# A change to a kernel

A Trainium2 kernel in raw Bass. Each change is traced through the code before it is run; then its result is given, and at the end why.

## The inputs

From the reference program:

~~~python
D_MODEL = 1024
BATCH = 1
SEQ = 256
DEPTH = 1
DEC_BATCH = 8
DEC_SEQ = 1
PAST_LEN = 2048
PAGE_SIZE = 128
N_META = 16
H_A = 4
DK_A = 128
DV_A = 128
D_A_K = H_A * DK_A
D_A_V = H_A * DV_A
H_B = 4
DK_B = 128
DV_B = 128
D_B_K = H_B * DK_B
D_B_V = H_B * DV_B
CONV_W = 4
D_CONV = 2 * D_B_K + D_B_V
CHUNK = 64
D_IN = 2 * D_A_K + 2 * D_A_V + D_CONV + 2 * H_B + D_B_V + 2 * D_MODEL
N_EXPERTS = 32
TOP_K = 4
D_FF = D_MODEL
SWIGLU_LIMIT = 7.0
SWIGLU_ALPHA = 1.702
MOE_BLOCK = 128
RMS_EPS = 1e-6
L2_EPS = 1e-6
kernel_name = "hgrn2_gdn_parallel_moe_step"
~~~

The reference program's inputs, by name, type and shape:

~~~text
x_prompt: float32 [1, 256, 1024]
x_sample: float32 [8, 1, 1024]
state_hgrn: float32 [1, 8, 4, 128, 128]
state_gdn: float32 [1, 8, 4, 128, 128]
state_conv: float32 [1, 8, 3, 1536]
meta_tokens: float32 [16, 1024]
lb_param: float32 [2, 512]
norm_mix: float32 [1, 1024]
w_in: float32 [1, 1024, 6152]
conv_w: float32 [1, 4, 1536]
a_log: float32 [1, 4]
dt_bias: float32 [1, 4]
hgrn_norm_w: float32 [1, 128]
gdn_norm_w: float32 [1, 128]
w_oa: float32 [1, 512, 1024]
w_ob: float32 [1, 512, 1024]
w_out: float32 [1, 1024, 1024]
norm_ffn: float32 [1, 1024]
w_router: float32 [1, 1024, 32]
b_router: float32 [1, 32]
w_gu: float32 [1, 32, 1024, 2048]
b_gu: float32 [1, 32, 2048]
w_down: float32 [1, 32, 1024, 1024]
b_down: float32 [1, 32, 1024]
norm_final: float32 [1024]
~~~

## The kernel

This version passes the check below. Parts that the changes do not touch are left out, as marked.

~~~python
import concourse.bass as bass
from concourse import mybir
from contextlib import ExitStack
F32 = mybir.dt.float32
BF16 = mybir.dt.bfloat16
I32 = mybir.dt.int32
U32 = mybir.dt.uint32
ALU = mybir.AluOpType
ACT = mybir.ActivationFunctionType
AX = mybir.AxisListType
RMS_EPS = 1e-6
L2_EPS = 1e-6
# ... lines 13 to 15 left out
def hybrid_decoder_step(nc, x_prompt, x_sample, state_hgrn, state_gdn, state_conv, meta_tokens, lb_param,
# ... lines 17 to 20 left out
    _, SEQ, D = x_prompt.shape
    NS = x_sample.shape[0]
    NM = meta_tokens.shape[0]
    _, _, H, DK, DV = state_hgrn.shape
# ... lines 25 to 34 left out
    TQ = T - SA
    TP = 96
    NI = T // TP
    C = 32
# ... lines 39 to 44 left out
    NBX = NE + (TQ * TOP_K) // CAP
# ... lines 46 to 61 left out
    LAST_BANKS = (5, 0, 3)
# ... lines 63 to 65 left out
    ROWS = (128, 128, NS)
    TILES = (2, 0, 1)
    TOK = (0, 128, 256)
    SMALL = 792
    DOWN0 = 16
    COMB0 = 26
    AHEAD = 4
# ... lines 73 to 75 left out
    with ctx:
# ... lines 77 to 85 left out
        x_tok = sb("x_tok", [128, NI, D])
# ... lines 87 to 89 left out
        ident = sb("ident", [128, 128])
# ... lines 91 to 94 left out
        diag = sb("diag", [128, C])
# ... lines 96 to 99 left out
        epsb = sb("epsb", [128, 1])
# ... lines 101 to 108 left out
        def wk(at, n, parts=128):
# ... lines 110 to 126 left out
        xh = wk(0, NI * D).rearrange("p (i d) -> p i d", i=NI)
# ... lines 128 to 133 left out
        b_f32 = projf[0:3 * NE, 0:3 * D]
        hid_g, hid_u, hid_s, hid = (projf[:, 512 * j:512 * j + 512] for j in range(4))
        hidT = projf[:, 2048:2560].rearrange("p (c t) -> p c t", c=4)
        y_out = projf[:, 2560:3072]
        hidT_last = projf[:, 11904:12416].rearrange("p (c t) -> p c t", c=4)
        share_last = projf[:, 13520:13520 + TQ]
# ... lines 140 to 143 left out
        share = projf[:, 13312:13312 + TQ // 2].bitcast(BF16)
        ident_bf = projf[:, 13456:13520].bitcast(BF16)
        y_parts = [a.bitcast(BF16) for a in (projf[:, 12832:13088], featf[:, 512:768], featf[:, 768:1024])]
# ... lines 147 to 150 left out
        sel_gu = projf[0:3 * NE, 12752:12752 + CAP // 2].bitcast(BF16)
        sel_dn = projf[0:3 * NE, 12784:12784 + CAP // 2].bitcast(BF16)
        nfin_b = featf[:, 1024:1024 + D]
        x2h = projf[:, 0:NI * D].rearrange("p (i d) -> p i d", i=NI)
# ... lines 155 to 160 stand in the diff
        held5 = featf[:, 512:2560]
        spA, spB = (wide[:, 2, 512 * j:512 * j + 512].rearrange("p (h v) -> p h v", h=H) for j in range(2))
        cv = [wk(3072 + 1536 * g, HT) for g in range(3)]
        g_tri = wk(0, NI * H * TP, TP).rearrange("p (i h t) -> p i h t", i=NI, h=H)
# ... lines 165 to 172 left out
        at = [0]
# ... lines 174 to 188 left out
        ss, rstd = small(NI), small(NI)
# ... lines 190 to 201 left out
        b3 = rsmall(3 * D // 2, parts=3 * NE).bitcast(BF16)
# ... lines 203 to 230 left out
        ps = ctx.enter_context(nc.psum_tensor("ps", [128, 8, 512], F32))
        psf = ps[:].rearrange("p b n -> p (b n)")
        bank = lambda j: ps[:, j, :]
        pair_dram = dram("pair_dram", [NP, C, C])
        inv_dram = dram("inv_dram", [NP, C, C])
        sg = {name: sem(name) for name in """
# ... lines 237 to 250 left out
            woa_in wob_in wout_in wout2_in wout_lo_used merged_ready oab_done mix_done x2_ready
            x2_summed x2_normed x2_high x2_rest x2_mid x2_low x2_turned xTa_ready xTb_ready lg_done sel_made route_in x2_root bias_in nfin_in
            route_consts top_exp rank_done cnt_done
            hot_built rows_picked rows_taken y_rest y_mid y_split hots_built share_turned
# ... lines 255 to 261 stand in the diff
        for owner, names in (("vector_mark", """
                eps_ready prm_ready lb_diff ab_copied ab_taken buf_taken g_pre g_ready conv_packed a_fg a_diff w_rt_ready G_taken lt_diff a_kdiff stA_diag kA_ready PT_ready MT_ready stA_packed qdec_ready kB_taken vB_taken inv_ready stB_packed stB_delta stB_diag top_diff nb_ready
                """), ("tensor_mark", """
                prm_turned ab_rows_done ab_done buf_turned vA_turned bcast_done conv_turned scA_done scB_done beta_done kA_turned kB_turned vB_turned wT_done stB_kS
# ... lines 266 to 285 left out
            def tell(self, ins, name, n=1):
                own, count = mark[name] if name in mark else (sg[name], n)
                ins.then_inc(own, 1)
                self.eng.wait_ge(own, count)
        block = ctx.enter_context(nc.Block())
        @block.sync
        def _(sp):
            sp.dma_start(x_tok[:, 0, :], x_prompt[0, 0:128, :]).then_inc(sg["x_in0"], 16)
            sp.dma_start(x_tok[:, 1, :], x_prompt[0, 128:256, :]).then_inc(sg["x_in1"], 16)
            sp.dma_start(x_tok[0:NS, 2, :], x_sample[:, 0, :]).then_inc(sg["x_in2"], 16)
            sp.dma_start(x_tok[S0:SA, 2, :], meta_tokens).then_inc(sg["x_in2"], 16)
            sp.dma_start(x_tok[SA:SE, 2, :], x_sample[:, 0, :]).then_inc(sg["x_in2"], 16)
# ... lines 298 to 345 left out
            for p in range(3):
                sp.dma_start(b_f32[NE * p:NE * p + NE, 0:2 * D], b_gu[0]).then_inc(sg["bias_in"], 16)
                sp.dma_start(b_f32[NE * p:NE * p + NE, 2 * D:3 * D], b_down[0]).then_inc(sg["bias_in"], 16)
# ... lines 349 to 353 left out
            sp.dma_start(br_b, b_router.to_broadcast([128, NE])).then_inc(sg["route_in"], 16)
# ... lines 355 to 429 left out
            nb = sp.value_load(nbi[0:1, 0:1], min_val=NE, max_val=NBX)
            for name, before in half_in[:6]:
                sp.sem_inc(sg[name], 16 * (NE - 1) - before)
            with sp.Fori(NE - 1, nb) as b:
# ... lines 434 to 446 left out
            e = expert(nb - 1)
# ... lines 448 to 456 left out
            sp.wait_ge(sg["prompt_stored"], 32)
            sp.wait_ge(sg["f_ready"], 2)
            sp.dma_start(y_prompt[0, 0:128, :], x_tok[:, 0, :]).then_inc(sg["out_stored"], 16)
            sp.wait_ge(sg["f_ready"], 3)
# ... lines 461 to 469 stand in the diff
            gp = nc.gpsimd
            def masked(out, pattern, base, mult, op=ALU.is_ge, fill=0.0):
                L(gp.affine_select(out=out, in_=out, compare_op=op, fill=fill, base=base, pattern=pattern,
                                   channel_multiplier=mult))
            L(gp.memset(ident[:], 0.0))
            masked(ident[:], [[-1, 128]], 0, 1, ALU.not_equal, 1.0)
            gp.sem_inc(sg["consts"], 1)
            L(gp.memset(w_ab[:, :, 2 * H:C], 0.0))
            L(gp.memset(ones[:], 1.0))
            L(gp.memset(tri, 1.0))
            masked(tri, [[C, NCC], [1, C]], 0, -1)
            masked(tri, [[-C, NCC], [0, C]], 0, 1)
            L(gp.memset(diag[:], 0.0))
            L(gp.memset(lead[:], 1.0))
            for m, base in ((causal, 0), (strict, -1)):
                L(gp.memset(m[:], 1.0))
                for h in range(H):
                    masked(m[C * h:C * h + C], [[1, C]], base, -1)
            for h in range(H):
                masked(diag[C * h:C * h + C], [[-1, C]], 0, 1, ALU.not_equal, 1.0)
                masked(lead[C * h:C * h + C], [[0, 1]], -S0, 1)
                masked(lead[C * h:C * h + C], [[0, 1]], SA - 1, -1)
            for g0, g1, n in ((Q_, F_, SA), (F_, G_, S0), (G_, QB_, SA), (QB_, Z_, S0), (Z_, NFT, SA)):
                L(gp.memset(proj[:, g0:g1, 0:n], 0.0))
# ... lines 494 to 499 stand in the diff
                             pattern=[[1, C], [-1, C]], channel_multiplier=0).then_inc(mark["pairX_one"][0], 1)
            pool.wait_ge(sg["stA_in"], 16)
            pool.wait_ge(*mark["a_fg"])
            for b in range(NS):
                L(gp.tensor_tensor(st4[:, b], st4[:, b], smf[:, :, b:b + 1].to_broadcast([128, H, DV]), ALU.mult))
            gp.sem_inc(mark["stA_decayed"][0], 1)
# ... lines 506 to 508 left out
            gp.tensor_tensor(flat4(G_), flat4(G_), flat4(F_), ALU.mult).then_inc(sg["silu_done"], 1)
            pool.wait_ge(sg["n_sig"], 2)
            gp.tensor_tensor(flat4(Z_), flat4(Z_), W1, ALU.mult).then_inc(sg["silu_done"], 1)
            pool.wait_ge(sg["stB_in"], 16)
            pool.wait_ge(sg["G_exps"], 2)
            for b in range(NS):
                L(gp.tensor_tensor(st4[:, b], st4[:, b], sbeg[:, :, b:b + 1].to_broadcast([128, H, DV]), ALU.mult))
            gp.sem_inc(mark["stB_decayed"][0], 1)
# ... lines 517 to 519 left out
            iot = lambda out, pattern, base, mult: L(gp.iota(out, pattern=pattern, base=base, channel_multiplier=mult,
                                                             allow_small_or_imprecise_dtypes=True))
            L(gp.memset(lower, -1.0))
            for q in range(2):
                masked(lower[:, q:q + 1], [[0, 1]], -NE * (q + 1), 1)
            gp.sem_inc(sg["route_consts"], 1)
# ... lines 526 to 531 left out
            L(gp.memset(eh3, 0.0))
            for q in range(3):
                masked(eh3[:, 0:NE], [[-1, NE]], -NE * q, 1, ALU.not_equal, 1.0)
            L(gp.memset(triT, 1.0))
# ... lines 536 to 538 left out
            L(gp.tensor_copy(ident_bf, ident[:]))
            pool.wait_ge(sg["prompt_stored"], 32)
            for a in (rank, gate, lg, selm, m8):
                L(gp.memset(a, 0.0))
            gp.sem_inc(sg["route_consts"], 1)
            L.tell(gp.memset(projf[:, 10368:10880], 0.0), "parts_zero")
            def pick(out, b, name):
                gp.tensor_copy(out, eh3[:, bass.ds(b, 1)].to_broadcast([3 * NE, CAP])).then_inc(sg[name], 1)
# ... lines 547 to 550 left out
            L.tell(gp.tensor_tensor(smp_x2h, smp_x2h, smp_parts[C:C + NS, :], ALU.subtract), "x2_rest", 2)
            pool.wait_ge(sg["x2_high"], 3)
            L.tell(gp.tensor_tensor(x2h[:, 1, :], x2h[:, 1, :], x2_parts[1][:, 0, :], ALU.subtract), "x2_rest", 3)
            pool.wait_ge(sg["x2_mid"], 2)
            L.tell(gp.tensor_tensor(smp_parts[2 * C:2 * C + NS, :], smp_x2h, smp_mid, ALU.subtract), "x2_low", 2)
            pool.wait_ge(sg["x2_mid"], 3)
            L.tell(gp.tensor_tensor(x2_parts[1][:, 2, :], x2h[:, 1, :], x2_parts[1][:, 1, :], ALU.subtract), "x2_low", 3)
            pick(sel_dn, 0, "sel_dn_ready")
            gp.sem_inc(sg["sel_dn_ready"], AHEAD)
            pool.wait_ge(sg["gate_clipped"], AHEAD + 1)
            pick(sel_gu, 1, "sel_gu_ready")
            pool.wait_ge(*mark["nb_ready"])
            nb = pool.value_load(nbi[0:1, 0:1], min_val=NE, max_val=NBX)
            with pool.Fori(1, nb) as b:
# ... lines 565 to 567 left out
                pool.wait_ge(sg["gate_clipped"], AHEAD + b + 1)
# ... lines 569 to 571 left out
        def _(pe):
# ... lines 573 to 576 left out
            tr(bank(0)[:, 0:74], prm_rows[0:74, :], ident[0:74, 0:74]).then_inc(mark["prm_turned"][0], 1)
            for i in range(NI):
                r = X_ROWS[i]
                pe.wait_ge(sg["x_normed"], i + 1)
                for k in range(KT):
                    last = tr(bank(2 + 2 * i + k // 4)[:, r * (k % 4):r * (k % 4) + r], xh[0:r, i, 128 * k:128 * k + 128],
                              ident[0:r, 0:r])
# ... lines 584 to 734 left out
            def turnA(j):
# ... lines 736 to 738 left out
                tr(bank(5)[:, 0:128], o_sb, ident[:]).then_inc(sg["oA_turned"], 1)
# ... lines 740 to 783 left out
            def turnB(j):
# ... lines 785 to 789 left out
                tr(bank(6)[:, 0:128], o_sb, ident[:]).then_inc(sg["oB_turned"], 1)
# ... lines 791 to 876 left out
            def turn_samples():
                pe.wait_ge(sg["x2_ready"], 1)
                for k in range(KT):
                    last = tr(bank(2)[:, NS * k:NS * k + NS], x_tok[0:NS, 2, 128 * k:128 * k + 128], ident[0:NS, 0:NS])
                last.then_inc(sg["x2_turned"], 1)
            LOGIT_BANK = (6, 0, 2)
            def logits(p, k0=0, k1=KT):
                i = TILES[p]
                r = ROWS[i]
                if p == 0:
                    pe.wait_ge(*mark["w_rt_ready"])
                for k in range(k0, k1):
# ... lines 889 to 892 left out
                    last = mm(bank(LOGIT_BANK[i])[0:r, 0:NE], xnT[:, k, TOK[i]:TOK[i] + r], w_rt[:, k, :],
# ... lines 894 to 896 left out
            def count_ranks(p):
                pe.wait_ge(sg["sel_made"], p + 1)
                i = TILES[p]
                r = ROWS[i]
                out = bank(7)[0:r, NE * i:NE * i + NE]
                last = mm(out, triT[0:r, 0:r], selm[0:r, i, :], start=True, stop=p == 0)
                for o in range(p):
                    ro = ROWS[TILES[o]]
# ... lines 905 to 946 left out
            for i in range(NI):
                r = ROWS[i]
# ... lines 949 to 965 left out
            def turn_rows(b):
                pe.wait_ge(sg["rows_taken"], b + 1)
                pe.sem_inc(sg["wait_passed"], 1)
                for c in range(4):
                    last = tr(turned[:, c, :], xg[:, 256 * (c // 2) + c % 2:256 * (c // 2) + 256:2], ident[:])
                last.then_inc(sg["xg_turned"], 1)
            def turn_share(b):
                pe.wait_ge(sg["hots_built"], AHEAD + b + 1)
                for i in range(NI):
                    r = ROWS[i]
                    mm(bank(7)[:, TOK[i]:TOK[i] + r], hots[:, i, :], ident_bf[:, 0:r], start=True, stop=True)
# ... lines 977 to 1012 stand in the diff
                for c in range(4):
                    last = tr(hid_T[:, c, :], hid[:, c::4], ident[:])
                last.then_inc(sg["hid_turned"], 1)
            def gate_up(b, count01, spared=False, late=False, turn=False, share_of=None, next_rows=True, add_of=None, held=False):
# ... lines 1017 to 1022 left out
                for k in range(KT):
# ... lines 1024 to 1049 left out
                    if add_of is not None and k >= 5:
                        if k == 5:
                            pe.wait_ge(sg["y_split"], AHEAD + add_of + 1)
                        combine(6 * add_of + COMB0, k - 5)
            def down(b, add_at=(0, 2, 4), turns=False, h=hidT, spared=False, y=4, late=False):
                pe.wait_ge(sg["sel_dn_ready"], AHEAD + b + 1)
                if y == 4:
                    pe.wait_ge(sg["y_ready"], AHEAD + b + 1)
                for j in range(2):
                    mm(bank(y)[64 * j:64 * j + 64, :], sel_dn, b3[:, 2048 + 512 * j:2560 + 512 * j], start=True, stop=False)
                pe.wait_ge(sg["hidT_ready"], AHEAD + b + 1)
                for k in range(KT):
# ... lines 1062 to 1080 left out
                    if k in add_at:
                        if k == add_at[0]:
                            pe.wait_ge(sg["y_split"], AHEAD + b)
                        combine(6 * b + COMB0 - 6, add_at.index(k))
# ... lines 1085 to 1090 left out
            for name in ("share_turned", "hid_turned"):
                pe.sem_inc(sg[name], AHEAD)
            pe.sem_inc(sg["gu_used"], GU0)
            pe.sem_inc(sg["down_used"], DOWN0)
            pe.sem_inc(sg["comb_taken"], COMB0)
            pe.wait_ge(sg["hot_built"], 2)
            pe.wait_ge(sg["x2_normed"], NI)
            for j in range(2):
                last = mm(bank(2)[64 * j:64 * j + 64, :], hot_f32, x2h[:, 1, 512 * j:512 * j + 512], start=False, stop=True)
# ... lines 1100 to 1109 left out
            nb = pe.value_load(nbi[0:1, 0:1], min_val=NE, max_val=NBX)
# ... lines 1111 to 1117 left out
            with pe.Fori(NE - 3, nb - 2) as b:
# ... lines 1119 to 1121 left out
            gate_up(nb - 1, 8 * NE + 16, late=True, turn=True, share_of=nb - 3, next_rows=False, add_of=nb - 3)
            down(nb - 2, (), turns=True, late=True)
            turn_share(nb - 1)
            down(nb - 1, (), h=hidT_last, spared=True, y=2)
            pe.wait_ge(sg["y_split"], AHEAD + nb - 1)
            pe.sem_inc(sg["wait_passed"], 1)
            pe.wait_ge(sg["comb_taken"], 6 * nb + COMB0 - 12)
            pe.sem_inc(sg["wait_passed"], 1)
            combine_under(0)
            pe.wait_ge(sg["share_ready"], AHEAD + nb + 1)
            pe.wait_ge(sg["y_ready"], AHEAD + nb + 1)
            combine_last(0)
            pe.wait_ge(sg["up_clipped"], nb + 1)
            combine_under(1)
# ... lines 1136 to 1141 stand in the diff
            f = nc.scalar.activation
            act.dma_start(prm_rows[0:KT, :], norm_mix.rearrange("l (k p) -> (l k) p", p=128)).then_inc(sg["prm_in"], 16)
            act.dma_start(prm_rows[8:16, :], lb_param.rearrange("r (h p) -> (r h) p", p=128)).then_inc(sg["prm_in"], 16)
            act.dma_start(prm_rows[16:64, :], conv_w.rearrange("l j (f p) -> (l j f) p", p=128)).then_inc(sg["prm_in"], 16)
# ... lines 1146 to 1148 left out
            act.dma_start(alb, a_log.to_broadcast([TP, H])).then_inc(sg["par_in"], 16)
            act.dma_start(dtb, dt_bias.to_broadcast([TP, H])).then_inc(sg["par_in"], 16)
            act.wait_ge(*mark["eps_ready"])
            L(f(smx[:, 0, 0:1], epsb[:, 0:1], ACT.Sqrt))
            for i in range(NI):
                r = X_ROWS[i]
                act.wait_ge(sg[f"x_in{i}"], 16 if i < 2 else 48)
                L(f(xh[0:r, i, :], x_tok[0:r, i, :], ACT.Square, accum_out=ss[0:r, i:i + 1]))
                L.tell(f(rstd[0:r, i:i + 1], ss[0:r, i:i + 1], ACT.Sqrt, scale=1.0 / D, bias=epsb[0:r, 0:1]), "x_summed", i + 1)
            act.wait_ge(*mark["prm_ready"])
            for i in range(NI):
                r, c0 = X_ROWS[i], X_COL[i]
                act.wait_ge(sg["x_turned"], 2 * i + 2)
                for k in range(4, KT):
                    last = f(feat[:, k, c0:c0 + r], bank(3 + 2 * i)[:, r * (k - 4):r * (k - 4) + r], ACT.Copy,
                             scale=prmT[:, k:k + 1])
# ... lines 1165 to 1187 left out
            L.tell(f(Gl, Gl, ACT.Ln, bias=1.0), "g_exp")
# ... lines 1189 to 1202 left out
            L.tell(f(wideh(2), group(F_), ACT.Sigmoid, scale=-1.0), "a_sig", 3)
            take_tiles(20, 24)
            conv_sigmoid(2)
            for g in range(2):
                act.wait_ge(sg["conv_done"], g + 1)
                L.tell(f(cvh(g), group(QB_ + H * g), ACT.Square), "sq_ready", g + 1)
# ... lines 1209 to 1212 left out
            L.tell(f(vtA, by_chunk(psf[:, 0:NCH * DV]), ACT.Copy), "vA_taken", 1)
# ... lines 1214 to 1216 left out
            for g in range(2):
                act.wait_ge(sg["l2_done"], g + 1)
                L.tell(f(cv[g], psf[:, 1536 * (1 - g):1536 * (1 - g) + HT], ACT.Ln, bias=epsb[:, 0:1]), "l2_log", g + 1)
            for g in range(2):
                L.tell(f(cv[g], cv[g], ACT.Exp, scale=-0.5), "l2_root", g + 1)
            act.wait_ge(*mark["a_diff"])
            L.tell(f(wideh(0), group(F_), ACT.Exp), "a_exp", 1)
            L.tell(f(group(F_), group(F_), ACT.Exp, scale=-1.0), "a_exp", 2)
# ... lines 1225 to 1265 left out
            def root_B(j):
                act.wait_ge(sg["oB_done"], j + 1)
                L(f(sq_out, bank(4)[:, 0:DV], ACT.Square, scale=float(DV) ** -0.5, accum_out=ssB[:, j:j + 1]))
                L.tell(f(ssB[:, j:j + 1], ssB[:, j:j + 1], ACT.Sqrt, bias=epsb[:, 0:1]), "oB_root", j + 1)
# ... lines 1270 to 1286 left out
            def square_sum(p):
                i = TILES[p]
                r = ROWS[i]
                act.wait_ge(sg["x2_ready"], 2 * p + 1)
                junk = x2h[:, i, :] if p else smp_junk
                L(f(junk, x_tok[0:r, i, :], ACT.Square, accum_out=ss[0:r, i:i + 1]))
                L.tell(f(rstd[0:r, i:i + 1], ss[0:r, i:i + 1], ACT.Sqrt, scale=1.0 / D, bias=epsb[0:r, 0:1]), "x2_summed", p + 1)
            def take_xT(p):
                i = TILES[p]
                act.wait_ge(sg["x2_turned"], 2 * p if p else 1)
                if p:
                    ins = f(xnT[:, 0:4, TOK[i]:TOK[i] + 128], bank((6, 0)[i]).rearrange("p (k t) -> p k t", k=4), ACT.Copy)
                else:
                    ins = f(xnT[:, :, TOK[i]:TOK[i] + NS], bank(2)[:, 0:KT * NS].rearrange("p (k t) -> p k t", k=KT), ACT.Copy)
                L.tell(ins, "xTa_ready", p + 1)
            def normed(p):
                i = TILES[p]
                r = ROWS[i]
                act.wait_ge(sg["x2_root"], p + 1)
                L.tell(f(x2h[:, i, :] if p else smp_x2h, x_tok[0:r, i, :], ACT.Copy, scale=rstd[0:r, i:i + 1]), "x2_normed", p + 1)
            def high(i, n):
                L.tell(f(x2_parts[i][:, 0, :], x2h[:, i, :], ACT.Copy), "x2_high", n)
            def middle(i, n):
                act.wait_ge(sg["x2_rest"], n)
                L.tell(f(x2_parts[i][:, 1, :], x2h[:, i, :], ACT.Copy), "x2_mid", n)
# ... lines 1312 to 1329 left out
            act.sem_inc(sg["y_ready"], AHEAD + 1)
            act.sem_inc(sg["hidT_ready"], AHEAD)
# ... lines 1332 to 1334 left out
            def sigmoid(b):
                act.wait_ge(sg["gate_clipped"], AHEAD + b + 1)
                f(hid_s, hid_g, ACT.Sigmoid, scale=SWIGLU_ALPHA).then_inc(sg["sig_ready"], 1)
            def take_hidT(b, out=hidT):
                act.wait_ge(sg["hid_turned"], AHEAD + b + 1)
                f(out, bank(3).rearrange("p (c t) -> p c t", c=4), ACT.Copy).then_inc(sg["hidT_ready"], 1)
            def take_y(b, last=False):
                act.wait_ge(sg["down_used"], DOWN0 + 4 * b + 4)
                act.wait_ge(sg["share_ready"], AHEAD + b + 2)
                act.wait_ge(sg["y_split"], AHEAD + b)
                g = gs_last if last else gs
                ins = f(y_out, bank(2 if last else 4), ACT.Copy, scale=g[:, 0:1])
                if not last:
                    ins = f(y_parts[0], bank(2 if last else 4), ACT.Copy, scale=g[:, 0:1])
                ins.then_inc(sg["y_ready"], 1)
                if not last:
                    act.wait_ge(sg["y_rest"], AHEAD + b + 1)
                    f(y_parts[1], y_out, ACT.Copy).then_inc(sg["y_mid"], 1)
# ... lines 1353 to 1361 left out
            sigmoid(0)
            act.wait_ge(sg["gu_used"], GU0 + KT + 5)
            take_hidT(0)
            take_rows(2)
# ... lines 1366 to 1371 stand in the diff
                take_y(b - 1)
                take_hidT(b)
                take_rows(b + 2)
            sigmoid(nb - 2)
            take_y(nb - 3)
            take_hidT(nb - 2)
            sigmoid(nb - 1)
            take_hidT(nb - 1, hidT_last)
# ... lines 1380 to 1395 stand in the diff
            L = Steps(dve, "dve_step")
            v = nc.vector
            tt, ts, stt = v.tensor_tensor, v.tensor_scalar, v.scalar_tensor_tensor
            group = lambda g: proj[:, g:g + H, :]
            flat = lambda g: proj[:, g:g + H, :].rearrange("p h t -> p (h t)")
            last_dim = lambda a: a.rearrange("p i (h o) -> p i h o", o=1)
            L.tell(v.memset(epsb[:], RMS_EPS), "eps_ready")
            dve.wait_ge(*mark["prm_turned"])
            L.tell(v.tensor_copy(prmT, bank(0)[:, 0:74]), "prm_ready")
            for i in range(NI):
                r = X_ROWS[i]
                dve.wait_ge(sg["x_summed"], i + 1)
                L(v.reciprocal(rstd[0:r, i:i + 1], rstd[0:r, i:i + 1]))
                L.tell(ts(xh[0:r, i, :], x_tok[0:r, i, :], rstd[0:r, i:i + 1], None, ALU.mult), "x_normed", i + 1)
            for i in range(NI):
# ... lines 1411 to 1413 left out
                w = prmT[:, 0:4].rearrange("p (k o) -> p k o", o=1).to_broadcast([128, 4, r])
# ... lines 1415 to 1421 left out
            L(tt(smx[:, 0, 0:H], lbt, omlb, ALU.add))
            L(v.reciprocal(smx[:, 0, 0:H], smx[:, 0, 0:H]))
            L(tt(lbt, lbt, smx[:, 0, 0:H], ALU.mult))
            L(ts(omlb, lbt, -1.0, 1.0, ALU.mult, ALU.add))
# ... lines 1426 to 1432 left out
            dtb3 = dtb.rearrange("p (o h) -> p o h", o=1).to_broadcast([TP, NI, H])
            alb3 = alb.rearrange("p (o h) -> p o h", o=1).to_broadcast([TP, NI, H])
            L(tt(Gt, ab[:, :, 0:H], dtb3, ALU.add))
# ... lines 1436 to 1439 left out
            L(tt(gt, gt, Gl, ALU.add))
            L(tt(gt, gt, alb3, ALU.mult))
            L(ts(gt, gt, -1.0, None, ALU.mult))
            L(tt(g_smp, ident[0:TP, SA:SE].rearrange("p (o b) -> p o b", o=1).to_broadcast([TP, H, NS]),
                 gt[:, 0, :].rearrange("p (h o) -> p h o", o=1).to_broadcast([TP, H, NS]), ALU.mult))
            L(v.tensor_reduce(unsampled, ident[0:TP, SA:SE], AX.X, ALU.add))
            L(ts(unsampled, unsampled, -1.0, 1.0, ALU.mult, ALU.add))
            L(ts(gt[:, 0, :], gt[:, 0, :], unsampled, None, ALU.mult))
            L(tt(g_tri, tri.rearrange("p (a b) t -> p a (b t)", a=1).to_broadcast([TP, NI * H, TP])
                 .rearrange("p (i h) t -> p i h t", i=NI), last_dim(gt).to_broadcast([TP, NI, H, TP]), ALU.mult))
# ... lines 1450 to 1456 left out
            cw = lambda j: prmT[:, 16 + FC * j:16 + FC * j + FC].rearrange("p (f o) -> p f o", o=1).to_broadcast([128, FC, NS])
            L(tt(smx, conv_pack[:, :, 0:NS], cw(CW - 1), ALU.mult))
            for j in range(CW - 1):
                L(tt(smy, bufT[:, :, :, j], cw(j), ALU.mult))
                L(tt(smx, smx, smy, ALU.add))
            for g in range(3):
                cvg = cv[g].rearrange("p (h t) -> p h t", h=H)
                L(v.memset(cvg[:, :, 0:S0], 0.0))
                for h in range(H):
# ... lines 1466 to 1468 left out
                    for s in range(1, CW):
                        w = prmT[:, 16 + FC * (CW - 1 - s) + fi:17 + FC * (CW - 1 - s) + fi]
                        L(stt(out=cvg[:, h, S0:T], in0=raw[:, fi, S0 - s:T - s], scalar=w, in1=cvg[:, h, S0:T],
                              op0=ALU.mult, op1=ALU.add))
# ... lines 1473 to 1478 left out
            L(stt(out=flat(Q_), in0=flat(Q_), scalar=SCALE, in1=W0, op0=ALU.mult, op1=ALU.mult))
            for h in range(H):
                L(ts(wideh(1)[:, h, :], wideh(1)[:, h, :], omlb[:, h:h + 1], lbt[:, h:h + 1], ALU.mult, ALU.add))
            L(tt(wideh(2), wideh(2), omlb.rearrange("p (h o) -> p h o", o=1).to_broadcast([128, H, T]), ALU.mult))
# ... lines 1483 to 1487 left out
            for h in range(H):
                L(v.tensor_tensor_scan(wideh(1)[:, h, :], keep[:], proj[:, F_ + h, :], 0.0, ALU.mult, ALU.add))
            chunked = lambda a: a.rearrange("p (n t) -> p n t", t=C)
            NN = HT // C
            L.tell(tt(chunked(flat(F_)), chunked(W1), chunked(W1)[:, :, C // 2 - 1:C // 2].to_broadcast([128, NN, C]),
                      ALU.subtract), "a_diff")
            dve.wait_ge(sg["l2_root"], 1)
            L(stt(out=flat(QB_), in0=flat(QB_), scalar=SCALE, in1=cv[0], op0=ALU.mult, op1=ALU.mult))
# ... lines 1496 to 1560 left out
            def add_outer(r, outer, added):
                dve.wait_ge(sg[outer], r + 1)
                for h in range(H):
                    st = st4[:, 4 * r:4 * r + 4, h, :]
                    tt(st, st, bank(h).rearrange("p (b v) -> p b v", b=4), ALU.add).then_inc(sg[added], 1)
            def update(S, dec, h, n, done):
                if n == 0:
                    v.tensor_copy(S[:, h, :], bank(h)[:, 0:DV]).then_inc(sg[done], 1)
                else:
                    stt(out=S[:, h, :], in0=S[:, h, :], scalar=dec[:, h, n:n + 1], in1=bank(h)[:, 0:DV],
                        op0=ALU.mult, op1=ALU.add).then_inc(sg[done], 1)
# ... lines 1572 to 1709 left out
            def select(p):
# ... lines 1711 to 1713 left out
                L(stt(out=lg[0:r, i, :], in0=bank((6, 0, 2)[i])[0:r, 0:NE], scalar=rstd[0:r, i:i + 1], in1=br_b[0:r],
                      op0=ALU.mult, op1=ALU.add))
# ... lines 1716 to 1718 left out
                L(tt(oneh[0:r], iota_e[0:r].rearrange("p (o e) -> p o e", o=1).to_broadcast([r, TOP_K, NE]),
                     i8f[0:r].rearrange("p (j o) -> p j o", o=1).to_broadcast([r, TOP_K, NE]), ALU.is_equal))
                L.tell(v.tensor_reduce(selm[0:r, i, :], oneh[0:r].rearrange("p j e -> p e j"), AX.X, ALU.add), "sel_made", p + 1)
                L(ts(selb[0:r, i], selm[0:r, i], FAR, -FAR, ALU.mult, ALU.add))
            def rest_of_first():
                dve.wait_ge(sg["x2_high"], 1)
                L.tell(tt(x2h[:, 0, :], x2h[:, 0, :], x2_parts[0][:, 0, :], ALU.subtract), "x2_rest", 1)
            def place(p):
                i = TILES[p]
                r = ROWS[i]
                dve.wait_ge(sg["rank_done"], max(p + 1, 2))
                L(tt(rank[0:r, i, 0:NE], bank(7)[0:r, NE * i:NE * i + NE], selb[0:r, i], ALU.add))
                out = (hot_smp, hot[:, 0, :], hot_f32)[p]
                ins = tt(out, iota_s[0:r, 0:CAP], rank[0:r, i, 0:1].to_broadcast([r, CAP]), ALU.is_equal)
# ... lines 1733 to 1746 left out
            L.tell(tt(x2_parts[0][:, 2, :], x2h[:, 0, :], x2_parts[0][:, 1, :], ALU.subtract), "x2_low", 1)
# ... lines 1748 to 1754 left out
            over_tiles = lambda a: a.rearrange("p (o e) -> p o e", o=1).to_broadcast([128, NI, NE])
            def build_hot(b):
                tt(hot, iota_s[:, 0:CAP].rearrange("p (o s) -> p o s", o=1).to_broadcast([128, NI, CAP]),
                   rank[:, :, bass.ds(b, 1)].to_broadcast([128, NI, CAP]), ALU.is_equal).then_inc(sg["hot_built"], 1)
            def build_hots(b):
                tt(hots, iota_s.rearrange("p (o s) -> p o s", o=1).to_broadcast([128, NI, 128]),
                   rank[:, :, bass.ds(b, 1)].to_broadcast([128, NI, 128]), ALU.is_equal)
# ... lines 1762 to 1764 left out
            for name in ("hots_built", "hid_ready", "gate_clipped", "y_rest", "y_mid", "y_split"):
                dve.sem_inc(sg[name], AHEAD)
            dve.sem_inc(sg["share_ready"], AHEAD + 1)
            dve.sem_inc(sg["comb_done"], 4 * NI)
            dve.sem_inc(sg["up_clipped"], 1)
            L.tell(tt(ge, lg, m8[:, :, 0:1].to_broadcast([128, NI, NE]), ALU.subtract), "top_diff")
# ... lines 1771 to 1774 left out
            w_norm = norm_pair.rearrange("p (d c o) -> p c d o", d=2, o=1).to_broadcast([128, 4, 2, CAP])
# ... lines 1776 to 1783 left out
            L(v.tensor_reduce(gsum, ge, AX.X, ALU.add))
            L(ts(gsum, gsum, 0.5, None, ALU.max))
            L(v.reciprocal(gsum, gsum))
            L(tt(gate[:, :, 0:NE], ge, gsum.rearrange("p (i o) -> p i o", o=1).to_broadcast([128, NI, NE]), ALU.mult))
            def hidden(b, more=True):
# ... lines 1789 to 1791 left out
                dve.wait_ge(sg["gate_clipped"], AHEAD + b + 1)
# ... lines 1793 to 1796 left out
                stt(out=hid_u, in0=hid_u, scalar=1.0, in1=hid_g, op0=ALU.add, op1=ALU.mult).then_inc(sg["gu_mult"], 1)
# ... lines 1798 to 1800 left out
            def take_share(b, out=share, g=gs):
                dve.wait_ge(sg["share_turned"], AHEAD + b + 1)
                v.tensor_copy(out, bank(7)[:, 0:TQ])
                v.tensor_reduce(g, bank(7)[:, TQ:TQ + 3], AX.X, ALU.add).then_inc(sg["share_ready"], 1)
            def split_y(b):
                dve.wait_ge(sg["y_ready"], AHEAD + b + 2)
                tt(y_out, y_out, y_parts[0], ALU.subtract).then_inc(sg["y_rest"], 1)
                dve.wait_ge(sg["y_mid"], AHEAD + b + 1)
                tt(y_parts[2], y_out, y_parts[1], ALU.subtract).then_inc(sg["y_split"], 1)
            def after_rows(b):
                dve.wait_ge(sg["rows_picked"], b)
                build_hot(b)
# ... lines 1813 to 1824 stand in the diff
                L(stt(out=ext, in0=cnt, scalar=float(n), in1=ext, op0=ALU.is_gt, op1=ALU.add))
                n += CAP
            L(v.tensor_tensor_scan(inc, ones[:, 0:NE], ext, 0.0, ALU.mult, ALU.add))
            L(tt(off, inc, ext, ALU.subtract))
            xe = [128, XB, NE]
            per_x = lambda a: a.rearrange("p (x o) -> p x o", o=1).to_broadcast(xe)
            per_e = lambda a: a.rearrange("p (o e) -> p o e", o=1).to_broadcast(xe)
# ... lines 1832 to 1835 left out
            L(v.tensor_reduce(exb, ehy, AX.X, ALU.add))
# ... lines 1837 to 1839 left out
            L(stt(out=selb, in0=over_tiles(off), scalar=float(CAP), in1=rank[:, :, 0:NE], op0=ALU.mult, op1=ALU.add))
            for i in range(NI):
                L(tt(ehy, ehx, per_e(selb[:, i, :]), ALU.mult))
                L(v.tensor_reduce(rank[:, i, NE:NE + XB], ehy, AX.X, ALU.add))
                L(tt(rank[:, i, NE:NE + XB], rank[:, i, NE:NE + XB], xoff, ALU.subtract))
                L(tt(ehy, ehx, per_e(gate[:, i, 0:NE]), ALU.mult))
                L(v.tensor_reduce(gate[:, i, NE:NE + XB], ehy, AX.X, ALU.add))
            L(ts(nblk, inc[0:1, NE - 1:NE], float(NE), None, ALU.add))
# ... lines 1848 to 1853 left out
            nb = dve.value_load(nbi[0:1, 0:1], min_val=NE, max_val=NBX)
# ... lines 1855 to 1857 left out
            with dve.Fori(2, nb - 1) as b:
# ... lines 1859 to 1862 left out
                build_hots(b - 1)
                after_rows(b + 2)
            take_share(nb - 3)
            split_y(nb - 3)
# ... lines 1867 to 1873 stand in the diff
            split_y(nb - 2)
            def add_last(i):
                r = ROWS[i]
                dve.wait_ge(sg["comb_done"], 3 * nb + 7 + i)
# ... lines 1878 to 1899 stand in the diff
def kernel(**inputs):
    import numpy as _np
    import concourse.bacc as _bacc
    from concourse import mybir as _mybir
# ... lines 1904 to 1922 left out
~~~

## The check

Each version is built for the chip and then run in the instruction-level simulator with its race detector on. The run must end, and the outputs must be finite and agree with the reference within bounds. A version can fail by a data race, a semaphore race, a deadlock, NaN or inf, wrong values, a read of memory that it has not written, or a refusal by the build. The simulator fills memory that was never written with NaN and refuses most reads of bytes that still belong to an earlier tile. The race detector takes semaphore waits and drains, with what follows from them, as order. Queue order serves between TensorE's matmuls and transposes, except in the row-tile case below; on another engine it does not order a compute instruction's write after an earlier compute instruction's read, whatever the distance. It also counts as data races, when nothing orders them, two engines on one PSUM bank and 32-partition quadrant, reads included; two matmuls from different row tiles of one tiling mode into one bank and quadrant; and two Pool instructions in which different Q7 cores both read or both write the same 16 partitions, the cores being counted from each operand's start partition. A wait on an engine's compute instruction covers its earlier compute instructions. Most reads of SBUF or PSUM bytes last written under another tensor's name are refused, padding included.

## Change 1, to the kernel above

~~~diff
--- before.py
+++ after.py
@@ -155,6 +155,11 @@
         x2_parts = [projf[:, a:a + 1536].bitcast(BF16).rearrange("p (q d) -> p q d", q=3) for a in (3072, 4608)]
         smp_parts = projf[:, 10368:10880].bitcast(BF16)
         smp_x2h = x_tok[C:C + NS, 2, :]
+        QROWS = 3 * C + NS
+        smp_q = x_tok[:, 2, 0:256]
+        nfin_q = x_tok[:, 2, 256:512]
+        quarter_sum = x_tok[:, 2, 512:640]
+        quarter = lambda c: slice(C * c, C * c + NS)
         smp_mid = projf[C:C + NS, 12832:13344].bitcast(BF16)
         smp_junk = projf[0:NS, 11904:12416].bitcast(BF16)
         held4 = [projf[:, a:a + 512] for a in (2048, 2560, 10880, 11392)]
@@ -255,7 +260,7 @@
             spare_in0 spare_in1 late_in0 late_in1 pair_norm_in
             gu_used down_used wait_passed xg_turned xg_ready sel_gu_ready sel_dn_ready b3_ready b3_less parts_zero last_in0 last_in1 last_added held_in0 held_in1
             gate_clipped up_clipped sig_ready gu_mult hid_ready hid_turned hidT_ready y_ready
-            share_ready comb_done comb_taken f_summed f_ready smp_moved out_stored
+            share_ready comb_done comb_taken f_summed f_ready smp_spread smp_squared smp_total out_stored
              act_step pool_step dve_step
         """.split()}
         mark = {}
@@ -461,9 +466,10 @@
             sp.dma_start(y_prompt[0, 128:256, 0:512], x_tok[:, 1, 0:512]).then_inc(sg["out_stored"], 16)
             sp.wait_ge(sg["f_ready"], 4)
             sp.dma_start(y_prompt[0, 128:256, 512:D], x_tok[:, 1, 512:D]).then_inc(sg["out_stored"], 16)
-            sp.wait_ge(sg["f_ready"], 6)
-            sp.dma_start(y_sample[:, 0, :], x_tok[0:NS, 2, :]).then_inc(sg["out_stored"], 16)
-            sp.wait_ge(sg["out_stored"], 64)
+            sp.wait_ge(sg["f_ready"], 5)
+            for c in range(2):
+                sp.dma_start(y_sample[:, 0, 256 * c:256 * c + 256], smp_q[quarter(c)]).then_inc(sg["out_stored"], 16)
+            sp.wait_ge(sg["out_stored"], 112)
         @block.gpsimd
         def _(pool):
             L = Steps(pool, "pool_step")
@@ -494,6 +500,8 @@
             L(gp.memset(keep[:], 1.0))
             L(gp.memset(keep[:].rearrange("p (c t) -> p c t", t=C)[:, :, 0:1], 0.0))
             gp.sem_inc(sg["consts"], 1)
+            for a, n in ((C, C), (2 * C, 2 * C)):
+                L(gp.memset(x_tok[a:a + n, 2, 0:640], 0.0))
             pool.wait_ge(sg["x_turned"], 2 * NI)
             L(gp.memset(pairX, 0.0))
             gp.affine_select(out=pairX, in_=pairX, compare_op=ALU.not_equal, fill=1.0, base=0,
@@ -977,36 +985,53 @@
                 for i in range(NI):
                     last = mm(bank(7)[:, TQ:TQ + 3], hots[:, i, :], gate_b[:, i, :], start=i == 0, stop=i == NI - 1)
                 last.then_inc(sg["share_turned"], 1)
+            def samples_add(out, by, y, start, stop):
+                for c in (0, 2, 1, 3):
+                    a, n = 64 * (c // 2), 256 * (c % 2)
+                    last = mm(out[quarter(c), 0:256], by[a:a + 64, TOK[2]:TOK[2] + NS], y[a:a + 64, n:n + 256],
+                              start=start, stop=stop)
+                return last
             def combine(taken, i):
                 pe.wait_ge(sg["comb_taken"], taken + 2 * i)
                 if i == 2:
                     pe.sem_inc(sg["wait_passed"], 1)
                 for q in range(3):
+                    if i == 2:
+                        last = samples_add(bank(5), share, y_parts[q], q == 0, q == 2)
+                        continue
                     for j in range(2):
                         r = ROWS[i]
                         last = mm(bank(5 + j)[0:r, :], share[64 * j:64 * j + 64, TOK[i]:TOK[i] + r],
                                   y_parts[q][64 * j:64 * j + 64, :], start=q == 0, stop=q == 2)
                 last.then_inc(sg["comb_done"], 1)
             def samples_under():
-                pe.wait_ge(sg["smp_moved"], 1)
-                pe.wait_ge(sg["y_ready"], AHEAD + nb)
+                pe.wait_ge(sg["comb_taken"], 6 * nb + COMB0 - 12)
                 pe.sem_inc(sg["wait_passed"], 1)
-                for j in range(2):
-                    a = 64 * j
-                    mm(bank(LAST_BANKS[2] + j)[0:NS, :], ident[a:a + NS, a:a + NS], x_tok[a:a + NS, 2, 512 * j:512 * j + 512],
-                       start=True, stop=False)
+                for c in range(4):
+                    mm(bank(LAST_BANKS[2])[quarter(c), 0:256], ident[quarter(c), quarter(c)], smp_q[quarter(c)], start=True, stop=False)
             def combine_under(i):
                 r = ROWS[i]
                 for q in range(3):
+                    if i == 2:
+                        samples_add(bank(LAST_BANKS[i]), share, y_parts[q], False, False)
+                        continue
                     for j in range(2):
                         mm(bank(LAST_BANKS[i] + j)[0:r, :], share[64 * j:64 * j + 64, TOK[i]:TOK[i] + r],
-                           y_parts[q][64 * j:64 * j + 64, :], start=q == 0 and i < 2, stop=False)
+                           y_parts[q][64 * j:64 * j + 64, :], start=q == 0, stop=False)
             def combine_last(i):
                 r = ROWS[i]
-                for j in range(2):
-                    last = mm(bank(LAST_BANKS[i] + j)[0:r, :], share_last[64 * j:64 * j + 64, TOK[i]:TOK[i] + r],
-                              y_out[64 * j:64 * j + 64, :], start=False, stop=True)
+                if i == 2:
+                    last = samples_add(bank(LAST_BANKS[i]), share_last, y_out, False, True)
+                else:
+                    for j in range(2):
+                        last = mm(bank(LAST_BANKS[i] + j)[0:r, :], share_last[64 * j:64 * j + 64, TOK[i]:TOK[i] + r],
+                                  y_out[64 * j:64 * j + 64, :], start=False, stop=True)
                 last.then_inc(sg["comb_done"], 1)
+            def samples_total():
+                pe.wait_ge(sg["smp_squared"], 1)
+                for c in range(4):
+                    last = mm(bank(LAST_BANKS[2] + 1)[:, 0:1], quarter_sum[quarter(c)], ss[quarter(c), 2:3], start=c == 0, stop=c == 3)
+                last.then_inc(sg["smp_total"], 1)
             def turn_hid(b):
                 pe.wait_ge(sg["hid_ready"], AHEAD + b + 1)
                 pe.sem_inc(sg["wait_passed"], 1)
@@ -1136,6 +1161,7 @@
             combine_last(1)
             combine_under(2)
             combine_last(2)
+            samples_total()
         @block.scalar
         def _(act):
             L = Steps(act, "act_step")
@@ -1366,6 +1392,10 @@
             act.wait_ge(*mark["nb_ready"])
             nb = act.value_load(nbi[0:1, 0:1], min_val=NE, max_val=NBX)
             act.wait_ge(sg["gu_used"], GU0 + KT + 6)
+            act.wait_ge(sg["smp_spread"], 1)
+            for c in range(4):
+                act.dma_start(nfin_q[quarter(c)], norm_final[256 * c:256 * c + 256].rearrange("(a d) -> a d", a=1)
+                              .to_broadcast([NS, 256])).then_inc(sg["nfin_in"], 16)
             act.dma_start(nfin_b, norm_final.rearrange("(a d) -> a d", a=1).to_broadcast([128, D])).then_inc(sg["nfin_in"], 16)
             with act.Fori(1, nb - 2) as b:
                 sigmoid(b)
@@ -1380,16 +1410,17 @@
             take_y(nb - 2)
             L(f(smx[:, 0, 0:1], epsb[:, 0:1], ACT.Sqrt))
             take_y(nb - 1, True)
-            for i in range(NI):
-                r = ROWS[i]
-                if i < 2:
-                    act.wait_ge(sg["last_added"], i + 1)
-                    x = x_tok[0:r, i, :]
-                else:
-                    act.wait_ge(sg["comb_done"], 3 * nb + 9)
-                    x = psf[0:r, 512 * LAST_BANKS[i]:512 * LAST_BANKS[i] + D]
-                L(f(x2h[0:r, i, :], x, ACT.Square, accum_out=ss[0:r, i:i + 1]))
-                L.tell(f(rstd[0:r, i:i + 1], ss[0:r, i:i + 1], ACT.Sqrt, scale=1.0 / D, bias=epsb[0:r, 0:1]), "f_summed", i + 1)
+            for i in range(2):
+                act.wait_ge(sg["last_added"], i + 1)
+                L(f(x2h[:, i, :], x_tok[:, i, :], ACT.Square, accum_out=ss[:, i:i + 1]))
+                L.tell(f(rstd[:, i:i + 1], ss[:, i:i + 1], ACT.Sqrt, scale=1.0 / D, bias=epsb[:, 0:1]), "f_summed", i + 1)
+            act.wait_ge(sg["comb_done"], 3 * nb + 9)
+            L.tell(f(x2h[0:QROWS, 0, 0:256], bank(LAST_BANKS[2])[0:QROWS, 0:256], ACT.Square, accum_out=ss[0:QROWS, 2:3]), "smp_squared")
+            act.wait_ge(sg["smp_total"], 1)
+            L.tell(f(rstd[:, 2:3], bank(LAST_BANKS[2] + 1)[:, 0:1], ACT.Sqrt, scale=1.0 / D, bias=epsb[:, 0:1]), "f_summed", 3)
+            act.wait_ge(sg["f_ready"], 5)
+            for c in range(2, 4):
+                act.dma_start(y_sample[:, 0, 256 * c:256 * c + 256], smp_q[quarter(c)]).then_inc(sg["out_stored"], 16)
             act.wait_ge(sg["conv_stored"], 144)
         @block.vector
         def _(dve):
@@ -1813,12 +1844,18 @@
             def add_back(done):
                 for i in range(NI):
                     dve.wait_ge(sg["comb_done"], done + i + 1)
+                    if i == 2:
+                        tt(smp_q[0:QROWS], smp_q[0:QROWS], bank(5)[0:QROWS, 0:256], ALU.add).then_inc(sg["comb_taken"], 2)
+                        continue
                     for j in range(2):
-                        r = ROWS[i]
-                        x = x_tok[0:r, i, 512 * j:512 * j + 512]
-                        tt(x, x, bank(5 + j)[0:r, :], ALU.add).then_inc(sg["comb_taken"], 1)
+                        x = x_tok[:, i, 512 * j:512 * j + 512]
+                        tt(x, x, bank(5 + j), ALU.add).then_inc(sg["comb_taken"], 1)
             hidden(0)
             after_rows(2)
+            for c in range(1, 4):
+                L(v.tensor_copy(smp_q[quarter(c)], x_tok[0:NS, 2, 256 * c:256 * c + 256]))
+            L.tell(v.tensor_copy(quarter_sum.rearrange("p (d t) -> p d t", d=4),
+                                 diag.rearrange("p (o t) -> p o t", o=1).to_broadcast([128, 4, C])), "smp_spread")
             L(ts(ext, cnt, float(CAP), None, ALU.is_gt))
             n = 2 * CAP
             while n < TQ:
@@ -1867,7 +1904,6 @@
             build_hots(nb - 2)
             add_back(3 * nb + 3)
             hidden(nb - 1, False)
-            L.tell(v.tensor_copy(x_tok[64:64 + NS, 2, 512:D], x_tok[0:NS, 2, 512:D]), "smp_moved", 1)
             take_share(nb - 2)
             build_hots(nb - 1)
             take_share(nb - 1, share_last, gs_last)
@@ -1878,22 +1914,22 @@
                 L.tell(tt(x_tok[0:r, i, :], x_tok[0:r, i, :], psf[0:r, 512 * LAST_BANKS[i]:512 * LAST_BANKS[i] + D], ALU.add),
                        "last_added", i + 1)
             def last_root(i):
-                r = ROWS[i]
                 dve.wait_ge(sg["f_summed"], i + 1)
-                L(v.reciprocal(rstd[0:r, i:i + 1], rstd[0:r, i:i + 1]))
-            def weigh(i, j, n):
-                r = ROWS[i]
-                half = slice(512 * j, 512 * j + 512)
-                x = x_tok[0:r, i, half] if i < 2 else bank(LAST_BANKS[i] + j)[0:r, :]
-                L.tell(stt(out=x_tok[0:r, i, half], in0=x, scalar=rstd[0:r, i:i + 1], in1=nfin_b[0:r, half],
-                           op0=ALU.mult, op1=ALU.mult), "f_ready", n)
+                L(v.reciprocal(rstd[:, i:i + 1], rstd[:, i:i + 1]))
+            def weigh(i, j):
+                x = x_tok[:, i, 512 * j:512 * j + 512]
+                L.tell(stt(out=x, in0=x, scalar=rstd[:, i:i + 1], in1=nfin_b[:, 512 * j:512 * j + 512],
+                           op0=ALU.mult, op1=ALU.mult), "f_ready", 2 * i + j + 1)
             add_last(0)
             add_last(1)
-            dve.wait_ge(sg["nfin_in"], 16)
-            for i in range(NI):
+            dve.wait_ge(sg["nfin_in"], 80)
+            for i in range(2):
                 last_root(i)
-                weigh(i, 0, 2 * i + 1)
-                weigh(i, 1, 2 * i + 2)
+                weigh(i, 0)
+                weigh(i, 1)
+            last_root(2)
+            L.tell(stt(out=smp_q[0:QROWS], in0=bank(LAST_BANKS[2])[0:QROWS, 0:256], scalar=rstd[0:QROWS, 2:3], in1=nfin_q[0:QROWS],
+                       op0=ALU.mult, op1=ALU.mult), "f_ready", 5)
 _INS = ["x_prompt", "x_sample", "state_hgrn", "state_gdn", "state_conv", "meta_tokens", "lb_param", "norm_mix",
         "w_in", "conv_w", "a_log", "dt_bias", "hgrn_norm_w", "gdn_norm_w", "w_oa", "w_ob", "w_out", "norm_ffn",
         "w_router", "b_router", "w_gu", "b_gu", "w_down", "b_down", "norm_final"]
~~~

### Trace

1. The hunks, in order.
- Views: `QROWS` = 3·32+8 = 104; `smp_q`, `nfin_q`, `quarter_sum` are columns 0:256, 256:512, 512:640 of `x_tok[:, 2]`; `quarter(c)` is partitions 32c..32c+8.
- Semaphores: `smp_moved` goes; `smp_spread`, `smp_squared`, `smp_total` come.
- Sync: waits `f_ready` 5, stores quarters 0 and 1, waits `out_stored` 112.
- Pool: memsets of `x_tok[32:64, 2, 0:640]` and `x_tok[64:128, 2, 0:640]`, placed before `wait_ge(sg["x_turned"], 2 * NI)`.
- Tensor: `samples_add` writes four quarters of one bank; `combine`, `combine_under`, `combine_last` use it; `samples_total` goes into bank 4 and is called last.
- Scalar: four DMAs into `nfin_q` after `smp_spread`; square of bank 3, root from bank 4, stores of quarters 2 and 3.
- Vector: `add_back` adds bank 5 rows 0:104 into `smp_q`; three spreading copies and the fill of `quarter_sum`; the `smp_moved` copy goes; `nfin_in` 80; a final `stt` telling `f_ready` 5.

2. Counts. `out_stored`: three prompt stores give 48, two sync and two scalar sample stores give 64, total 112. `nfin_in`: five DMAs, 80, and the wait is for the full count. `f_ready`: `weigh` gives 1 to 4, the sample `stt` gives 5, which both storing engines wait for. `comb_taken`: 2+2+2 = 6 per block as before, the last pair in one increment of 2. `combine` waits for `taken`, `taken + 2`, `taken + 4`, all even values that the count still passes through. `f_summed` reaches 1, 2, 3. No count blocks.

3. The Pool memsets against the input loads. Sync's first loads include three DMAs into the same tile: `x_tok[0:NS, 2, :]`, `x_tok[S0:SA, 2, :]` from `meta_tokens`, and `x_tok[SA:SE, 2, :]` from `x_sample`, all counting on `x_in2`. The memsets cover partitions 32 to 127, columns 0:640. Do they overlap? That depends on `S0`, `SA`, `SE`, whose definitions are left out. The printed lines bound them. `TQ = T - SA`, and `bank(7)[:, 0:TQ]` holds tokens at `TOK` = 0, 128, 256 with rows 128, 128, 8, so TQ = 264. `NI = T // TP` = 3 with TP = 96, and `keep` is rearranged with `t=C`, so T is a multiple of 32: 288, 320 or 352. `wide[:, 2, ...]` and `cv` at 1536 spacing allow HT = 4T up to 1536. The `lead` mask keeps rows S0..SA−1 inside a 32-row block, so SA ≤ 32. Then T = 264 + SA ≤ 296, so T = 288, SA = 24, S0 = 8 (16 meta rows), and `ident[0:TP, SA:SE]` broadcast to NS gives SE = 32. The loads fill partitions 0 to 31, the memsets start at 32. They are disjoint, and the first norm reads only rows those loads wrote.

4. The memsets against later users. `smp_x2h = x_tok[32:40, 2, :]` is written by scalar `normed(0)` far later. Each memset is wrapped in `L`, so Pool waits on it, and later Pool increments such as `pairX_one` and `route_consts` reach the other engines. The first memset starts at partition 32 and the second at 64, on different partitions, and `L` separates them, so the Q7 core rule is not met.

5. `samples_add` and row tiles. For c in the order 0, 2, 1, 3:
- c=0: a=0, n=0, operands on partitions 0:64, output partitions 0:8.
- c=2: a=64, n=0, operands 64:128, output 64:72.
- c=1: a=0, n=256, output 32:40.
- c=3: a=64, n=256, output 96:104.
Two row tiles write bank 5, but each quarter is its own quadrant and always comes from the same row tile. The Trainium skill, page "PSUM — Partial Sum Buffer", states that a first matmul clears written-bits per bank and quadrant, so four `start=True` groups in four quadrants stay independent. The column mapping 512·(c//2)+256·(c%2) = 256c agrees with `smp_q`.

6. Across calls on banks 5 and 6. `combine(·, 1)` writes bank 5 from row tile 0 over all partitions; `combine(·, 2)` then writes quadrants 2 and 3 of bank 5 from row tile 64. Its wait on `comb_taken` ≥ taken+4 follows vector's adds, which waited on `comb_done` for tile 1. The next block's `combine(·, 0)` waits for taken+6 the same way. `combine_under(0)` on banks 5, 6 waits for `6 * nb + COMB0 - 12`. All are ordered through semaphores.

7. Bank 3 at the end. `samples_under` uses `ident[quarter(c), quarter(c)]`: K = 8 at partition 32c, output quadrant c, so row tile 32c of a 32-row mode. `combine_under(2)` follows into the same quadrants with K = 64 from rows 0 or 64. For c=1 the rows are 32 then 0, for c=3 96 then 64. These are different tiling modes, and the stated race is between row tiles of one mode, so queue order applies. The dropped waits were `smp_moved` and `y_ready` ≥ AHEAD+nb. The call site is left out, but it comes after `combine_under(0)`, behind `y_ready` ≥ AHEAD+nb+1, which scalar signals after `take_hidT(nb - 1, hidT_last)` has read bank 3. The read of `smp_q` is covered by the `comb_taken` wait.

8. `samples_total`. Four matmuls write `bank(4)[:, 0:1]`, all 128 partitions, with `quarter_sum[quarter(c)]` and `ss[quarter(c), 2:3]` as operands. Trip c=0 starts at partition 0, c=1 at 32, c=2 at 64, c=3 at 96, each with K = 8 and M = 128. The Trainium skill, page "TensorE: Matmul & The Clock Gate", states that the row tile follows the operands' start partition and that matmuls in different row groups run concurrently. These four have one shape, hence one tiling mode, four different row tiles, and the same bank and every quadrant of it. Is there a wait between them? The only wait is `smp_squared` before the loop, and only `last` increments. Queue order does not serve across row tiles. The PSUM page reports this case as a collision error or, at one or two columns, silently wrong sums. The matmul for c=1 races with the one for c=0 on every schedule that reaches it.

9. Earlier candidates for another failure. `add_back` reads `bank(5)[0:104, 0:256]`; rows between the quarters hold tile 1's result, written just before, so they are finite. `smp_q` rows 8:32 hold the loaded meta and sample rows, rows 40:64 and beyond the zeros. `nfin_q` rows 0:8 are overwritten only after `smp_spread`, which follows the copies that read columns 256:1024. The copy into `x_tok[32:40, 2, 0:256]` overwrites `smp_x2h`, which Pool last reads for `x2_low` 2; vector has passed `hidden(0)`, downstream of the row pick that uses `smp_parts`, though those waits are left out. Bank 3's rows between quarters hold `hid_T` from earlier transposes. The vector copies have a single input from quadrant 0 and outputs at 32, 64, 96, which are legal starts.

10. Weighing. Counts close, the memsets are disjoint from the loads, and `samples_add` keeps row tiles in separate quadrants. The ordering on `smp_x2h` rests on unseen waits and would also be a data race. The certain fault is the four row tiles of `samples_total` accumulating into bank 4 with nothing between them. The forecast is a data race on PSUM, met at the end of the tensor program.

Verdict before the run: it fails with a data race (chance of passing: 7 in 100).

### Result

The version failed with a data race.

~~~text
PsumBankConflict: PSUM bank conflict (core 0): PE WRITE(ps) and the earlier PE WRITE(ps) both use PSUM bank 4, partitions 0-31, and nothing orders them: the earlier instruction is PE instruction #4696 and engine PE is only synchronized with PE instructions through #4695. PSUM collision: two Tensor Engine matmuls from different row tiles (stationary operands at SBUF partitions 0 and 32, tiling mode 32x128) write the same PSUM bank quadrant (partitions 0-127 and 0-127) without ordering. The PE array runs different row tiles of one tiling mode concurrently; on trn2 this is NRT error 1004 (PSUM_COLLISION) at 4 or more fp32 columns per matmul and silently wrong sums at 1-2 columns.
Prior Instruction I-3357 :  PE Matmult wait:S[smp_squared]>=1 out=[dt.float32@ps_set+2048:[[4096, 128], [1, 1]]] in=[dt.float32@sm_set+454:[[792, 8], [1, 1]], dt.float32@x_tok_set+2560:[[3072, 8], [1, 128]]] start_tensor_calc=True stop_tensor_calc=False tile_size=(32, 128) tile_position=(0, 0) 
Current Instruction I-3358 :  PE Matmult out=[dt.float32@ps_set+2048:[[4096, 128], [1, 1]]] in=[dt.float32@sm_set+25798:[[792, 8], [1, 1]], dt.float32@x_tok_set+100864:[[3072, 8], [1, 128]]] start_tensor_calc=False stop_tensor_calc=False tile_size=(32, 128) tile_position=(32, 0) 
~~~

## Trying a fix

Step 8 found this: I-3357 and I-3358 are `samples_total`'s trips c=0 and c=1, row tiles 0 and 32 of mode 32x128, both on bank 4 without order. One matmul over `0:QROWS` leaves one row tile; the `diag` pattern keeps in-between rows out of the quarters' sums.

~~~diff
--- before.py
+++ after.py
@@ -1030,6 +1030,5 @@
             def samples_total():
                 pe.wait_ge(sg["smp_squared"], 1)
-                for c in range(4):
-                    last = mm(bank(LAST_BANKS[2] + 1)[:, 0:1], quarter_sum[quarter(c)], ss[quarter(c), 2:3], start=c == 0, stop=c == 3)
+                last = mm(bank(LAST_BANKS[2] + 1)[:, 0:1], quarter_sum[0:QROWS], ss[0:QROWS, 2:3], start=True, stop=True)
                 last.then_inc(sg["smp_total"], 1)
             def turn_hid(b):
~~~

A single matmul with K = 104 has no partner in another row tile, and `smp_total` still rises once. Row 32c+t feeds only outputs 32d+t, so quarters sum the same four terms. The square writes `ss` on all 104 rows. The new risk is a non-finite in-between row, since zero times NaN is NaN, but bank 3 should hold finite transposed values there. A fault in the root, the last `stt` or the stores could still be hidden. Chance of passing: 87 in 100.

The patched version passed the check.

The run confirms that one matmul over `[0:QROWS]` is accepted and that the stores after it give matching outputs; the patched version was not run on a chip. The patch cures the fault: the other row tiles are gone, and no wait was added. It gives up the split into four K = 8 matmuls and nothing else of the change. The memsets, copies and DMAs passed together with it, and no run tested them alone.

## Why change 1 failed

The Trainium skill, page "PSUM — Partial Sum Buffer", gives the deciding rule: two TensorE writes from different row tiles of one tiling mode into one bank and quadrant collide unless software orders them. That page reports silently wrong sums at one or two columns, so a chip is exposed too. Before the change scalar's `accum_out` summed each whole sample row, and no matmul took part in that sum.

The trace in hindsight. Step 8 decided it. One claim of step 7 is false: it placed the call of `samples_under` after `combine_under(0)`, behind the wait for `y_ready` ≥ AHEAD+nb+1. Every line from `combine_under(0)` to the end of the tensor program is printed and none calls it, so the call stands earlier, in left-out lines, and that wait does not cover it.

Step 3 rested on the left-out definitions of `S0`, `SA` and `SE` and derived 8, 24, 32 from printed shapes. Step 7 rested on the left-out call site of `samples_under`, and step 9 on unseen waits before the copy over `smp_x2h`. The patched version changes only `samples_total` and keeps the memsets, the change of tiling mode on bank 3 and that copy, so the checker accepts all three. That pass settles nothing about them on the chip.

To carry over. When matmuls have operands that start at different partitions, as the pieces of a split contraction do, check whether two from different row tiles share a tiling mode and write one PSUM bank and quadrant with nothing but queue order between them, whether or not they accumulate or write the same columns. Queue order on TensorE does not order such row tiles.
